# A change to a kernel

A Trainium2 kernel in Tile. Each change is traced through the code before it is run; then its result is given, and at the end why.

## The inputs

From the reference program:

~~~python
D_MODEL = 1024
BATCH = 1
SEQ = 1024
DEPTH = 1
CHUNK = 64
EPS = 1e-6
SSD_WIDTH = D_MODEL
SSD_HEAD_DIM = 64
SSD_HEADS = SSD_WIDTH // SSD_HEAD_DIM
SSD_GROUPS = 2
SSD_STATE = 128
SSD_CONV = 4
SSD_XBC = SSD_WIDTH + 2 * SSD_GROUPS * SSD_STATE
SC_WIDTH = D_MODEL
SC_GROUPS = 16
SC_CONV = 3
MIX_WIDTH = SSD_WIDTH + SC_WIDTH
IN_SIZES = (SSD_WIDTH, SSD_XBC, SSD_HEADS, SC_WIDTH, SC_WIDTH, SC_WIDTH)
IN_COLS = SSD_WIDTH + SSD_XBC + SSD_HEADS + 3 * SC_WIDTH
FFN_HIDDEN = 2816
FFN_CONV = 3
DT_MIN = 0.001
DT_MAX = 0.1
kernel_name = "hybrid_ssd_shortconv_adaln_block"
_first_inputs = setup_inputs
_narrow_inputs = setup_inputs
~~~

The reference program's inputs, by name, type and shape:

~~~text
x: float32 [1, 1024, 1024]
c: float32 [1, 1024]
w_ada: float32 [1, 1024, 6144]
b_ada: float32 [1, 6144]
norm1_w: float32 [1, 1024]
w_in: float32 [1, 1024, 5648]
ssd_conv_w: float32 [1, 4, 1536]
ssd_conv_b: float32 [1, 1536]
dt_bias: float32 [1, 16]
a_log: float32 [1, 16]
d_skip: float32 [1, 16]
ssd_norm_w: float32 [1, 1024]
sc_conv_w: float32 [1, 3, 1024]
sc_norm_w: float32 [1, 1024]
w_out: float32 [1, 2048, 1024]
norm2_w: float32 [1, 1024]
w_up: float32 [1, 1024, 5632]
ffn_conv_w: float32 [1, 3, 5632]
ffn_conv_b: float32 [1, 5632]
w_down: float32 [1, 2816, 1024]
final_norm_w: float32 [1024]
~~~

## The kernel

This version passes the check below. Parts that the changes do not touch are left out, as marked.

~~~python
from contextlib import ExitStack
import numpy as np
import concourse.bass as bass
import concourse.tile as tile
from concourse import mybir
from concourse._compat import with_exitstack
F32 = mybir.dt.float32
F32R = mybir.dt.float32r
I32 = mybir.dt.int32
AF = mybir.ActivationFunctionType
ALU = mybir.AluOpType
P = 128
T = 1024
D = 1024
ND = D // P
NT = T // P
NH = 16
HD = 64
NF = 22
EPS = 1e-6
CH = NT * NH
V_N1, V_CW, V_CB, V_SW, V_SN, V_YN, V_N2 = 0, 8, 56, 68, 92, 100, 108
V_FW, V_FB, V_C, V_BA = 116, 248, 292, 300
NV = 348
C_ID, C_CC, C_IN, C_SU, C_ON, C_SEL, C_SI = 0, 128, 256, 384, 512, 640, 672
NC = 688
@with_exitstack
def block_kernel(ctx: ExitStack, tc: tile.TileContext, x, crow, w_adat, w_m, w_z, w_dt,
                 w_out, w_up, w_down, vecs, rows, fnw, consts, out):
    nc = tc.nc
    PSUM = bass.MemoryType.PSUM
    left, right = "left", "right"
    pc = ctx.enter_context(tc.tile_pool(name="pc", bufs=1, side=left))
    ph = tc.alloc_tile_pool(name="ph", bufs=32, side=left)
    pw = tc.alloc_tile_pool(name="pw", bufs=4, side=left)
    pt = tc.alloc_tile_pool(name="pt", bufs=4, side=left)
    psm = ctx.enter_context(tc.tile_pool(name="psm", bufs=2, side=right))
    pd = ctx.enter_context(tc.tile_pool(name="pd", bufs=1, space=bass.MemoryType.DRAM))
    pg = ctx.enter_context(tc.tile_pool(name="pg", bufs=2, space=PSUM))
    ps = ctx.enter_context(tc.tile_pool(name="ps", bufs=4, space=PSUM))
    uid = [0]
    def nm(s):
        uid[0] += 1
        return f"{s}{uid[0]}"
    def big():
        return pg.tile([P, T], F32, tag="pg", name=nm("pg"))
    def bank():
        return ps.tile([P, 512], F32, tag="ps", name=nm("ps"))
    def hhalf(dt=F32R):
        return ph.tile([P, 512], dt, tag="H", name=nm("H"))
    def hpage():
        return hhalf(), hhalf()
    def small(dt=F32):
        return psm.tile([P, 512], dt, tag="sm", name=nm("sm"))
    def tpage(dt=F32):
        return pt.tile([P, T], dt, tag="T", name=nm("T"))
    def halves(page):
        return page[:, 0:512], page[:, 512:]
    def rawpage():
        return pw.tile([P, 1024], F32, tag="raw", bufs=3, name=nm("raw"))
    vec = pc.tile([P, NV], F32, name="vec")
    cst = pc.tile([P, NC], F32, name="cst")
    rw = pc.tile([P, 3, NH], F32, name="rw")
    ident = cst[:, C_ID:C_ID + P]
    ones = cst[:, C_ON:C_ON + P]
    def col(i):
        return vec[:, i:i + 1]
    def rsqrt(src, n, inv, space=None):
        def t_():
            return space.pop() if space else pc.tile([P, n], F32, tag=f"rs{n}", bufs=8,
                                                     name=nm("rs"))
# ... lines 72 to 86 left out
        return y
    def split(hi, lo, src, scale=None, eng=None):
        if scale is None:
            nc.scalar.activation(hi, src, AF.Copy)
            (eng or nc.vector).tensor_tensor(lo, src, hi.bitcast(F32), op=ALU.subtract)
        else:
            nc.scalar.activation(hi, src, AF.Copy, scale=scale)
            nc.vector.scalar_tensor_tensor(lo, src, scale, hi.bitcast(F32), op0=ALU.mult,
                                           op1=ALU.subtract)
    def mm3(o, ah, al, bh, bl, start, stop):
        nc.tensor.matmul(o, ah, bh, start=start, stop=False)
        nc.tensor.matmul(o, ah, bl, start=False, stop=False)
        nc.tensor.matmul(o, al, bh, start=False, stop=stop)
    def gemm_ct(w, hT, lT):
        o = big()
        wh = w[0].rearrange("p (k c) -> p k c", c=P)
        wl = w[1].rearrange("p (k c) -> p k c", c=P)
        for hf in range(2):
            s = slice(hf * 512, hf * 512 + 512)
            for k in range(ND):
                mm3(o[:, s], wh[:, k, :], wl[:, k, :], hT[k][hf], lT[k][hf],
                    k == 0, k == ND - 1)
        return o
    def load_w(src, fold=None, pool=None):
        raw = rawpage()
        nc.sync.dma_start(raw, src)
        if fold is not None:
            r2 = raw.rearrange("p (k c) -> p k c", c=512)
            nc.vector.tensor_tensor(r2, r2, fold.unsqueeze(1).to_broadcast([P, 2, 512]),
                                    op=ALU.mult)
        pool = pool or pw
        h = pool.tile([P, 1024], F32R, tag="wh", bufs=None if pool is pw else 2, name=nm("wh"))
        l = pool.tile([P, 1024], F32R, tag="wl", bufs=None if pool is pw else 2, name=nm("wl"))
        split(h, l, raw)
        return h, l
    def crow_in(t):
        nc.sync.dma_start(t, crow.partition_broadcast(P))
        nc.scalar.activation(t, t, AF.Silu)
        return t
    def mod_tile(name):
        return pc.tile([P, ND], F32, name=name)
    def mod_sum(t, sec, k, cr, raw=None):
        raw = rawpage() if raw is None else raw
        nc.sync.dma_start(raw, w_adat[sec * ND + k])
        nc.vector.scalar_tensor_tensor(raw, raw, 1.0, cr, op0=ALU.mult, op1=ALU.mult,
                                       accum_out=t[:, k:k + 1])
    def mod_shift(t, k, n, sec):
        b = V_BA + sec * ND + k
        nc.vector.tensor_tensor(t[:, k:k + n], t[:, k:k + n], vec[:, b:b + n], op=ALU.add)
    def mod_scale(t, k, n, sec, nv):
        mod_shift(t, k, n, sec)
        nc.vector.scalar_tensor_tensor(t[:, k:k + n], t[:, k:k + n], 1.0,
                                       vec[:, nv + k:nv + k + n], op0=ALU.add, op1=ALU.mult)
    def gate_out(t, sec):
        mod_shift(t, 0, ND, sec)
        o = bank()
        nc.tensor.transpose(o[:ND, 0:P], t, ident)
        gt = pc.tile([ND, P], F32, tag="gt", name=nm("gt"))
        nc.scalar.activation(gt, o[:ND, 0:P], AF.Copy)
        gd = pd.tile([D], F32, name=nm("gd"))
        nc.sync.dma_start(gd.rearrange("(k p) -> k p", p=P), gt)
        return gd
    px = tc.alloc_tile_pool(name="px", bufs=1, side=right)
    X = px.tile([P, NT, D], F32, name="X")
    a1 = tc.alloc_tile_pool(name="a1", bufs=1, side=left)
    ssq = pc.tile([P, NT], F32, name="ssq")
    A1c, sh1 = mod_tile("A1c"), mod_tile("sh1")
    b1p = mod_tile("b1p")
    def bcpage():
        return a1.tile([P, T], F32, tag="BC", bufs=4, name=nm("bc"))
    def mod1(k):
        mod_sum(A1c, 1, k, cr, bcpage())
        nc.vector.tensor_scalar(A1c[:, k:k + 1], A1c[:, k:k + 1], b1p[:, k:k + 1], col(V_N1 + k),
                                op0=ALU.add, op1=ALU.mult)
        mod_sum(sh1, 0, k, cr, bcpage())
        nc.gpsimd.tensor_tensor(sh1[:, k:k + 1], sh1[:, k:k + 1], col(V_BA + k), op=ALU.add)
    def xload(q):
        for c in range(q * 4, q * 4 + 4):
            nc.sync.dma_start(X[:, c, :], x[c * P:(c + 1) * P, :])
    def xnorm(q):
        for c in range(q * 4, q * 4 + 4):
            junk = a1.tile([P, D], F32, tag="seg", bufs=2, name=nm("junk"))
# ... lines 169 to 183 left out
    nc.sync.dma_start(vec, vecs)
    nc.gpsimd.tensor_scalar(b1p, vec[:, V_BA + ND:V_BA + 2 * ND], 1.0, None, op0=ALU.add)
    xnorm(0)
    mod1(0)
# ... lines 188 to 195 left out
    def gpart(j, k, q):
        s = slice(q * 512, q * 512 + 512)
        ks = slice(k * P, (k + 1) * P)
        mm3(g8[j][:, s], w8[j][0][:, ks], w8[j][1][:, ks], hT[k][q], lT[k][q],
            k == 0, k == ND - 1)
    for k in range(ND):
# ... lines 202 to 204 left out
        for q in range(2):
            s = slice(q * 512, q * 512 + 512)
            o = bank()
            for i in range(4):
                nc.tensor.transpose(o[:, i * P:(i + 1) * P],
                                    X[:, q * 4 + i, k * P:(k + 1) * P], ident)
            nc.scalar.activation(xf[:, s], o, AF.Identity, scale=A1c[:, k:k + 1],
                                 bias=sh1[:, k:k + 1])
            split(hT[k][q], lT[k][q], xf[:, s])
            gpart(0, k, q)
        if k == 0:
# ... lines 216 to 218 left out
            wdr = a1.tile([P, ND, NH], F32, tag="cb", bufs=2, name="wdr")
            nc.sync.dma_start(wdr, w_dt)
            wdt = small(F32R)[:, 0:2 * CH].rearrange("p (k c) -> p k c", c=2 * NH)
            split(wdt[:, :, 0:NH], wdt[:, :, NH:2 * NH], wdr)
    for k in range(ND):
        for q in range(2):
            gpart(1, k, q)
    odt = [bank(), bank()]
    for k in range(ND):
        for q in range(2):
# ... lines 229 to 233 left out
    px = tc.alloc_tile_pool(name="px2", bufs=4, side=right, reuse_waits="tile")
    def xquarter(dt=F32):
        return px.tile([P, 4, 512], dt, tag="xq", name=nm("xq"))
    xq = [[xquarter(), xquarter()] for g in range(2)]
    def xv(c, g):
        return xq[g][c // 4][:, c % 4, :]
    dts = a1.tile([2 * NH, T], F32, tag="seg", bufs=2, name="dts")
    for hf in range(2):
        nc.vector.tensor_copy(dts[:, hf * 512:hf * 512 + 512], odt[hf][:2 * NH, :])
    o = bank()
    for c in range(NT):
        nc.tensor.matmul(o[:, c * NH:(c + 1) * NH], dts[:, c * P:(c + 1) * P],
                         cst[:2 * NH, C_SI:C_SI + NH], start=True, stop=True)
    def sm(name):
        return pc.tile([P, CH], F32, name=name)
    def hb(a):
        return a.unsqueeze(1).to_broadcast([P, NT, NH])
    def v3(a):
        return a.rearrange("p (c h) -> p c h", h=NH)
    dt, ccv, Ein, Dec, Cd = sm("dt"), sm("ccv"), sm("Ein"), sm("Dec"), sm("Cd")
    aneg = pc.tile([P, NH], F32, name="aneg")
# ... lines 255 to 272 left out
    nc.vector.tensor_tensor(v3(ac), v3(dt), hb(aneg), op=ALU.mult)
    o = bank()
    for i, cc in enumerate((C_CC, C_IN, C_SU, C_ON)):
        nc.tensor.matmul(o[:, i * P:(i + 1) * P], cst[:, cc:cc + P], ac, start=True, stop=True)
    nc.vector.tensor_copy(ccv, o[:, 0:P])
    ncv = sm("ncv")
    nc.vector.tensor_scalar(ncv, o[:, 0:P], -1.0, None, op0=ALU.mult)
    for i, d in ((1, Ein), (2, Dec), (3, Cd)):
        nc.scalar.activation(d, o[:, i * P:(i + 1) * P], AF.Exp)
    o = bank()
    nc.tensor.transpose(o[:, 0:P], ccv, ident)
    nc.scalar.activation(ccT, o[:, 0:P], AF.Copy)
    ccd = pd.tile([CH * P], F32, name="ccd")
    nc.sync.dma_start(ccd.rearrange("(p t) -> p t", t=P), ccT)
    B = [None, None]
    Cm = [None, None]
    def to_time(t, j):
        for q in range(2):
            o = bank()
            for i in range(4):
                c = q * 4 + i
                nc.tensor.transpose(o[:, i * P:(i + 1) * P], t[:, c * P:(c + 1) * P], ident)
            nc.scalar.activation(xq[j // 4][q][:, :, j % 4 * P:(j % 4 + 1) * P],
                                 o.rearrange("p (c d) -> p c d", d=P), AF.Copy)
    late = []
    def flush():
        while late:
            late.pop(0)()
    def xbc(j, g):
# ... lines 302 to 312 left out
        if j < 8:
            late.append(lambda t=t, j=j: to_time(t, j))
    with tc.manual_schedule(engines={mybir.EngineType.DVE}):
        for j in (8, 9):
            xbc(j, g8[j - 8])
    NQ = NF // 2
    tdn = [[pd.tile([P, T], F32, name=f"tdn{i}{q}") for q in range(2)] for i in range(NQ)]
    def sub(o, i0, i1, eng=None):
        (eng or nc.vector).tensor_tensor(o, i0, i1, op=ALU.subtract)
    def combine(i, src, dst, pages):
        pages0 = pages
        if i % 2 == 0 or pages:
            pages = pages or [a1.tile([P, T], F32, tag="seg", bufs=2, name=nm("cmb")) for q in range(2)]
            (a, c), (b, d) = [halves(t) for t in pages]
            io = [(t, slice(0, T), q) for q, t in enumerate(pages)]
        else:
            a, b, c = [a1.tile([P, 512], F32, tag="st", bufs=3, name=nm("cmb")) for q in range(3)]
            d = a1.tile([P, 512], F32, tag="xd", bufs=1, name=nm("cmb"))
            io = [(t, slice(h * 512, h * 512 + 512), q) for t, h, q in
                  ((a, 0, 0), (b, 0, 1), (d, 1, 1), (c, 1, 0))]
        for t, s, q in io:
            nc.sync.dma_start(t, src[q][:, s])
        eng = nc.gpsimd if pages0 else None
        sub(a, b, a, eng)
        sub(b, d, b)
        sub(d, d, a, eng)
        sub(c, c, d)
        for t, s, q in io:
            nc.sync.dma_start(dst[q][:, s], t)
    tout = [[pd.tile([P, T], F32, name=f"tout{i}{q}") for q in range(2)] for i in range(8)]
    cmb = list(range(NQ + 8))
    tmv = [[pd.tile([P, T], F32, name=f"tmv{k}{q}") for q in range(2)] for k in range(4)]
    def whole(o, k, q):
        nc.vector.tensor_tensor(o, hT[k][q].bitcast(F32), lT[k][q].bitcast(F32), op=ALU.add)
# ... lines 347 to 359 left out
    def combine_w(i, pages=None):
        w, t = (w_out, tout[i]) if i < 8 else (w_down, tdn[i - 8])
        m = i if i < 8 else i - 8
        combine(i, [w[0, m], w[1, m]], t, pages)
    g1, g2 = mod_tile("g1"), mod_tile("g2")
    NCMB = (1, 1, 2, 1, 2, 1, 2, 1, 2, 1)
# ... lines 366 to 374 left out
    def ssd(c, g):
# ... lines 376 to 378 left out
        seg = a1.tile([P, 8, P], F32, tag="seg", bufs=2, name=nm("seg"))
# ... lines 380 to 383 left out
        for h in range(8):
            nc.scalar.activation(seg[:, h, :], seg[:, h, :], AF.Exp,
                                 bias=ncv[:, i0 + h:i0 + h + 1])
        o = bank()
        nc.tensor.matmul(o[:, 0:P], B[g][:, cs], Cm[g][:, cs], start=True, stop=True)
        nc.tensor.transpose(o[:, P:2 * P], B[g][:, cs], ident)
        cb = a1.tile([P, P], F32, tag="cb", bufs=2, name=nm("cb"))
        nc.vector.tensor_tensor(cb, o[:, 0:P], cst[:, C_IN:C_IN + P], op=ALU.mult)
        bt = a1.tile([P, P], F32, tag="bt", bufs=2, name=nm("bt"))
# ... lines 393 to 395 left out
        def hv(a):
            return a.rearrange("p (h d) -> p h d", d=HD)
        def hc(a):
            return a[:, i0:i0 + 8].unsqueeze(2).to_broadcast([P, 8, HD])
        xd = a1.tile([P, 512], F32, tag="xd", bufs=1, name=nm("xd"))
        nc.vector.tensor_tensor(hv(xd), hv(xg), hc(dt), op=ALU.mult)
        y = bank()
        for h in range(8):
            nc.tensor.matmul(y[:, h * HD:(h + 1) * HD], seg[:, h, :],
                             xd[:, h * HD:(h + 1) * HD], start=True, stop=True)
        nc.gpsimd.tensor_tensor(hv(xg), hv(xg),
                                rw[:, 2, g * 8:g * 8 + 8].unsqueeze(2).to_broadcast(
                                    [P, 8, HD]), op=ALU.mult)
        nc.vector.tensor_tensor(xg, y, xg, op=ALU.add)
        if c > 0:
            yo = bank()
            nc.tensor.matmul(yo, Cm[g][:, cs], state[g], start=True, stop=True)
            tp = small()
            nc.vector.tensor_tensor(hv(tp), hv(yo), hc(Ein), op=ALU.mult)
            nc.vector.tensor_tensor(xg, xg, tp, op=ALU.add)
        if c < NT - 1:
            dx = small()
            nc.vector.tensor_tensor(hv(dx), hv(xd), hc(Dec), op=ALU.mult)
            so = bank()
            nc.tensor.matmul(so, bt, dx, start=True, stop=True)
            ns = a1.tile([P, 512], F32, tag="st", bufs=3, name=nm("st"))
            if c == 0:
                nc.scalar.activation(ns, so, AF.Copy)
            else:
                nc.gpsimd.tensor_tensor(hv(ns), hv(state[g]), hc(Cd), op=ALU.mult)
                nc.vector.tensor_tensor(ns, so, ns, op=ALU.add)
            state[g] = ns
# ... lines 428 to 430 left out
    pv = [None]
    wts = {}
    def w_half():
        if cur[0] is None:
            n = npage[0]
            npage[0] += 1
            pool, nb = (pv[0], 1) if pv[0] and n % 5 == 4 else (pw, None)
            h, l = [pool.tile([P, 1024], F32R, tag=t, bufs=nb, name=nm(t)) for t in ("wh", "wl")]
            cur[0] = (h[:, 512:], l[:, 512:])
            return h[:, 0:512], l[:, 0:512]
        r, cur[0] = cur[0], None
        return r
    def prep(p, srcs, s3_tile, two, sums, early=None):
        rg, rv = rawpage(), rawpage()
        W = wts[p] = {}
# ... lines 446 to 449 left out
        s3 = []
        def sp(name, src, eng=early):
            def f():
                W[name] = w_half()
                split(W[name][0], W[name][1], src if src is not None else s3[0], eng=eng)
            return f
        def sub3():
            s3.append(s3_tile())
            sums.tensor_tensor(s3[0], a11, a21, op=ALU.subtract)
        def tt(o, i0, i1, op):
            return lambda: sums.tensor_tensor(o, i0, i1, op=op)
        first = [sp("A11", a11, None)] + ([sp("A12", a12, None)] if two else [])
        rest = [sub3, tt(a21, a21, a22, ALU.add), tt(a11, a21, a11, ALU.subtract),
                sp("S2", a11), sp("S1", a21), sp("S3", None)]
        if not two:
            rest.append(sp("A12", a12))
        rest += [sp("A22", a22), tt(a12, a12, a11, ALU.subtract), sp("S4", a12)]
        if p == ("s", 0):
# ... lines 468 to 472 left out
    NS = len(spairs)
    def prep_s(p):
        return prep(("s", p), [w_m[i] for i in spairs[p]],
                    lambda: psc[0].tile([P, 512], F32, tag="t3", bufs=1, name=nm("s3")), p < 2,
                    nc.gpsimd if p > 3 else nc.vector)
    psc = [None]
    grow = pc.tile([P, D], F32, name="grow")
    yss = pc.tile([P, 2 * NT], F32, name="yss")
    A2c, sh2 = mod_tile("A2c"), mod_tile("sh2")
    ysd = [pd.tile([P, T], F32, name=f"ysd{j}") for j in range(8)]
    OPS = {n: [None] * 4 for n in ("B11", "B21", "T1", "T2", "T3", "T4", "B22")}
    def load_grow(gd):
        nc.sync.dma_start(grow, gd.partition_broadcast(P))
    def ssd_norm(g):
        r = rsqrt(yss[:, g * NT:(g + 1) * NT], NT, 1.0 / 512)
        for c in range(NT):
            nc.vector.tensor_scalar(xv(c, g), xv(c, g), r[:, c:c + 1], None, op0=ALU.mult)
    def ssd_tile(j, t):
        g, js = j // 4, slice(j % 4 * P, (j % 4 + 1) * P)
        for q in range(2):
            o = bank()
            for i in range(4):
                nc.tensor.transpose(o[:, i * P:(i + 1) * P], xv(q * 4 + i, g)[:, js], ident)
            nc.scalar.activation(t[:, q * 512:q * 512 + 512], o, AF.Copy, scale=col(V_YN + j))
        nc.sync.dma_start(ysd[j], t)
    def pair_ops(k, raw, h, l):
        nc.sync.dma_start(raw, tmv[k][0])
        split(h, l, raw)
        for i, n in enumerate(("T2", "T1")):
            OPS[n][k] = h[:, i * 512:i * 512 + 512], l[:, i * 512:i * 512 + 512]
    def quarter_pages():
        t = xquarter(F32R).rearrange("p a b -> p (a b)")
        return t[:, 0:T], t[:, T:]
# ... lines 506 to 540 left out
    psc[0] = tc.alloc_tile_pool(name="psc", bufs=1, side=left, reuse_waits="tile")
    def sc_page(tag, bufs):
        return psc[0].tile([P, T], F32, tag=tag, bufs=bufs, name=nm(tag))
    def add(o, i0, i1):
        nc.vector.tensor_tensor(o, i0, i1, op=ALU.add)
    def prod(o, wname, bname, p, start, stop, ks=range(4)):
        w, b_ = wts[p][wname], OPS[bname]
        for k in ks:
            s = slice(k * P, (k + 1) * P)
            mm3(o, w[0][:, s], w[1][:, s], b_[k][0], b_[k][1], start and k == 0,
                stop and k == 3)
    def prod_to(wname, bname, p):
        o = bank()
        prod(o, wname, bname, p, True, True)
        return o
    nxt = []
    def take(n):
        for _ in range(min(n, len(nxt))):
            nxt.pop(0)()
    for k in range(4):
        OPS["B11"][k] = hT[k][0], lT[k][0]
        OPS["B21"][k] = hT[k + 4][0], lT[k + 4][0]
        OPS["B22"][k] = hT[k + 4][1], lT[k + 4][1]
    std = pd.tile([16, T], F32, name="std")
    rd = pd.tile([16, T], F32, name="rd")
    sel = pc.tile([P, 32], F32R, name="sel")
    nc.vector.tensor_copy(sel, cst[:, C_SEL:C_SEL + 32])
    yd = [pd.tile([P, T], F32, name=f"yd{j}") for j in range(8)]
    def stats(j, q, tile):
        s = slice(q * 512, q * 512 + 512)
        t = []
        def squares():
            sq = psc[0].tile([P, 512], F32, tag="sq", bufs=3, name=nm("sq"))
            nc.scalar.activation(sq, acs[j][:, s], AF.Square)
            t.extend([sq, tile(F32R), tile(F32R)])
            split(t[1], t[2], sq)
        def sums():
            o = bank()
            nc.tensor.matmul(o[:32, :], sel, t[1], start=True, stop=False)
            nc.tensor.matmul(o[:32, :], sel, t[2], start=False, stop=True)
            d = t[0] if tile is small else tile(F32)
            nc.scalar.activation(d[:2, :], o[:2, :], AF.Copy)
            nc.scalar.dma_start(std[2 * j:2 * j + 2, s], d[:2, :])
        return squares, sums
    stq = []
    def stat():
        if stq and stq[0][0] is None:
            stq.pop(0)[1]()
        if stq:
            f = stq[0]
            f[0]()
            stq[0] = (None, f[1])
    def sc_stats(j0, j1, pg_):
        n = (j1 - j0) * 16
        st, *space = [pg_[:n, i * P:(i + 1) * P] for i in range(4)]
        nc.sync.dma_start(st, std[2 * j0:2 * j1].rearrange("g (c t) -> (g c) t", t=P))
        r = rsqrt(st, P, 1.0 / 64, space)
        nc.sync.dma_start(rd[2 * j0:2 * j1].rearrange("g (c t) -> (g c) t", t=P), r)
    def uts(tag):
        return psc[0].tile([P, 512], F32, tag=tag, bufs=1, name=nm(tag))
# ... lines 601 to 617 left out
    for tag, n, w in (("ac", 3, T), ("v", 1, T), ("u", 1, 512), ("t3", 1, 512), ("u2", 1, 512),
                      ("u3", 1, 512)):
        psc[0].tile([P, w], F32, tag=tag, bufs=n, name=nm("r"))
    k0, k1 = ("s", 0), ("s", 1)
    with tc.high_priority(offset=100):
        for f in w0:
            f()
        p1 = prod_to("A11", "B11", k0)
        u = uts("u")
        nc.scalar.activation(u, p1, AF.Copy)
        p2 = prod_to("A12", "B21", k0)
        gs = big()
        add(gs[:, 0:512], p2, u)
        p6 = prod_to("S2", "T2", k0)
        u2, u3 = uts("u2"), uts("u3")
        add(u2, p6, u)
    traw = []
    for k in (2, 3, 0, 1):
# ... lines 636 to 643 left out
        for i, n in enumerate(("T3", "T4")):
            OPS[n][k] = d[2 * i], d[2 * i + 1]
            split(d[2 * i], d[2 * i + 1], raw[:, i * 512:i * 512 + 512])
    tpages.append(sc_page("ac", 3))
    ssd_norm(1)
# ... lines 649 to 656 left out
    nc.scalar.activation(u, p1, AF.Copy)
    p2 = prod_to("A12", "B21", k1)
    gs1 = big()
    add(gs1[:, 0:512], p2, u)
    for j, t in enumerate(tpages):
        ssd_tile(4 + j, t)
    take(4)
    for k, raw in ((0, traw[2]), (1, traw[3])):
        h, l = quarter_pages()
        for i, n in enumerate(("T3", "T4")):
            OPS[n][k] = h[:, i * 512:i * 512 + 512], l[:, i * 512:i * 512 + 512]
            split(*OPS[n][k], raw[:, i * 512:i * 512 + 512])
    p6 = prod_to("S2", "T2", k1)
    take(20)
# ... lines 671 to 679 left out
    def mod_half(t, sec, k):
        if k == 0:
            hs[0] = pc.tile([P, 2, ND], F32, tag="hs", bufs=2, name=nm("hs"))
        for q in range(2):
            s, w = slice(q * 512, q * 512 + 512), small()
            nc.sync.dma_start(w, w_adat[sec * ND + k][:, s])
            nc.vector.scalar_tensor_tensor(w, w, 1.0, cr[:, s], op0=ALU.mult, op1=ALU.mult,
                                           accum_out=hs[0][:, q, k:k + 1])
        if k == ND - 1:
            add(t, hs[0][:, 0, :], hs[0][:, 1, :])
    for p in range(1, NS):
# ... lines 691 to 718 left out
        if p > 1:
            p2 = prod_to("A12", "B21", k0)
            add(gs[:, 0:512], p2, u)
        stat()
        take(2)
        p4 = prod_to("A22", "T4", k0)
        add(v[:, 0:512], p4, u3)
        stat()
        p3 = prod_to("S4", "B22", k0)
        stat()
        add(gs[:, 512:], p3, u2)
        take(20)
        for _ in range(min(len(mods), 4 if p % 3 else 0)):
            mod_half(*mods.pop(0))
        if p == 3:
            load_grow(gate_out(g1, 2))
        if p == 6:
            gd2 = gate_out(g2, 5)
        if p == NS - 2:
            sc_stats(0, 6, rawpage())
    pair_s(NS - 1, gs, v)
    mod_scale(A2c, 0, ND, 4, V_N2)
    mod_shift(sh2, 0, ND, 3)
    Y = [None] * 16
    pys = [None]
    def yhalf(dt=F32):
        return pys[0].tile([P, 512], dt, tag="ys", name=nm("ys"))
    for j in range(8):
        Y[j] = [hhalf(F32), hhalf(F32)]
    def ssd_load(q):
        for j in range(8):
            nc.sync.dma_start(Y[j][q], ysd[j][:, q * 512:q * 512 + 512])
    ssd_load(0)
    for f in stq:
        f[0]()
    psc[0].release()
    pys[0] = tc.alloc_tile_pool(name="pys", bufs=16, side=left, reuse_waits="tile")
    for j in range(8):
        Y[8 + j] = [yhalf(), yhalf()]
    def sc_pair(i, q):
        rt, s = halves(tpage()), slice(q * 512, q * 512 + 512)
        for h in range(2):
            j = 2 * i + h
            y = Y[8 + j][q]
            nc.sync.dma_start(y, yd[j][:, s])
            for g in range(2):
                nc.sync.dma_start(rt[h][g * 64:(g + 1) * 64, :],
                                  rd[2 * j + g, s].partition_broadcast(64))
            nc.vector.scalar_tensor_tensor(y, y, col(V_SN + j), rt[h], op0=ALU.mult, op1=ALU.mult)
    def sw_operands(Y, load, eng=None):
        def m1(i):
            return Y(i)[0], load(i, 0, 0), []
        def m2(i):
            gl, gr, vl, vr = Y(i)
            return vl, load(i, 0, 1), [lambda: sub(gl, gl, gr, eng), lambda: add(gr, gr, vr)]
        def m5(i):
            gl, gr, vl, vr = Y(i)
            return gr, load(i, 2, 0), [lambda: sub(gr, vr, gl)]
        def m6(i):
            gl, gr, vl, vr = Y(i)
            return gr, load(i, 3, 1), [lambda: sub(vl, vl, gr, eng)]
        def m3(i):
            return Y(i)[2], load(i, 1, 1), []
        def m7(i):
            return Y(i)[0], load(i, 3, 0), []
        def m4(i):
            return Y(i)[3], load(i, 2, 1), []
        return m1, m2, m5, m6, m3, m7, m4
    def acc_banks():
        return list(halves(big())) + [bank(), bank()]
    def operand(f, i, ring, eng=None):
        h, l = ring()
        a, w, after = f(i)
        split(h[:, 0:512], l[:, 0:512], a)
        split(h[:, 512:], l[:, 512:], w, eng=eng)
        for g in after:
            g()
        return h[:, 0:512], l[:, 0:512], h[:, 512:], l[:, 512:]
    def dmm(o, c, op, start, stop):
        ah, al, bh, bl = op
        cs = slice(c * P, (c + 1) * P)
        mm3(o, ah[:, cs], al[:, cs], bh, bl, start, stop)
    later = []
    def defer(n):
        for _ in range(min(n, len(later))):
            later.pop(0)()
    def product(f, n, ring, o=None, i0=0, i1=None, pops=1, eng=None):
        o = o or acc_banks()
        for i in range(i0, n if i1 is None else i1):
            op = operand(f, i, ring, eng)
            for c in range(4):
                dmm(o[c], c, op, i == 0, i == n - 1)
            defer(pops)
        return o
    nring = [0]
    wq = [None]
    def ring_o():
        n = nring[0]
        nring[0] += 1
        if n == 0 or n > 15 and n % 3 == 0:
            return tpage(F32R), tpage(F32R)
        return [pw.tile([P, T], F32R, tag=t, name=nm(t)) for t in ("wh", "wl")]
    NM2 = 3
    quarters = [(i, 0, 0) for i in range(7)] + [(i, 0, 1) for i in range(NM2)] + [(7, 0, 0)]
    quarters += [(i, 0, 1) for i in range(NM2, 8)]
    for page, half in ((2, 0), (3, 1), (1, 1), (3, 0), (2, 1)):
        quarters += [(i, page, half) for i in range(8)]
    ahead = []
    def fetch():
        if not quarters:
            return
        i, page, half = quarters.pop(0)
        if wq[0] is None:
            t, wq[0] = halves(rawpage())
        else:
            t, wq[0] = wq[0], None
        src = w_out[page, i] if page < 2 else tout[i][page - 2]
        nc.sync.dma_start(t, src[:, half * 512:half * 512 + 512])
        ahead.append(t)
    def load_o(i, page, half):
        fetch()
        return ahead.pop(0)
    def Yo(i):
        return Y[2 * i] + Y[2 * i + 1]
    m1, m2, m5, m6, m3, m7, m4 = sw_operands(Yo, load_o)
    def gate(t, c, hf):
        s = slice(hf * 512, hf * 512 + 512)
        nc.vector.tensor_tensor(t, t, grow[:, s], op=ALU.mult)
        add(xa[c][:, s], xa[c][:, s], t)
    def hset():
        return [hhalf(F32) for c in range(4)]
    for j, f in enumerate(stq):
        later += [f[1]] + [lambda j=j: sc_pair(j, 0)] * (j < 3)
    for _ in range(4):
        fetch()
    later += [lambda: ssd_load(1), lambda: sc_stats(6, 8, pgs)]
    pgs = hhalf(F32)
    o = product(m1, 8, ring_o, i1=7, pops=2, eng=nc.gpsimd)
    later += [lambda: sc_pair(3, 0)] + [lambda i=i: sc_pair(i, 1) for i in range(4)]
    o2 = product(m2, 8, ring_o, i1=NM2, eng=nc.gpsimd)
    op = operand(m1, 7, ring_o)
    for c in range(4):
        dmm(o[c], c, op, False, True)
    px.release()
    pxa = tc.alloc_tile_pool(name="pxa", bufs=1, side=right, reuse_waits="tile")
    xa = [pxa.tile([P, D], F32, name=f"xa{c}") for c in range(NT)]
    later += [lambda c=c: nc.sync.dma_start(xa[c], x[c * P:(c + 1) * P, :]) for c in range(NT)]
    acc = hset()
    for c in range(4):
        nc.scalar.activation(acc[c], o[c], AF.Copy)
    o = product(m2, 8, ring_o, o2, NM2, eng=nc.gpsimd)
    c11 = hset()
    for c in range(4):
        add(c11[c], o[c], acc[c])
    later += [lambda: None] * 2 + [lambda c=c: gate(c11[c], c, 0) for c in range(4)]
    o = product(m5, 8, ring_o, eng=nc.gpsimd)
    u4 = hset()
    for c in range(4):
        nc.scalar.activation(u4[c], o[c], AF.Copy)
    o = product(m6, 8, ring_o)
    for c in range(4):
        add(acc[c], o[c], acc[c])
        add(u4[c], u4[c], acc[c])
    o = product(m3, 8, ring_o)
    c12 = hset()
    for c in range(4):
        add(c12[c], o[c], u4[c])
    x2d = [pd.tile([P, D], F32, name=f"x2d{c}") for c in range(NT)]
    sqs = [None] * NT
    def x_square(c, hf):
        if sqs[c] is None:
            sqs[c] = pc.tile([P, 2], F32, tag="sq1", bufs=NT, name=nm("sq1"))
        nc.scalar.activation(small(), xa[c][:, hf * 512:hf * 512 + 512], AF.Square,
                             accum_out=sqs[c][:, hf:hf + 1])
    def x_norm(c):
        nc.sync.dma_start(x2d[c], xa[c])
        if c < 4:
            x_square(c, 1)
        x_square(c, 0)
        sq = sqs[c]
        nc.vector.tensor_tensor(sq[:, 0:1], sq[:, 0:1], sq[:, 1:2], op=ALU.add)
        r = rsqrt(sq[:, 0:1], 1, 1.0 / D)
        xn[c] = xa[0] if c == NT - 1 else xa[c]
        if c < NT - 1:
            nc.scalar.activation(xn[c], xa[c], AF.Copy, scale=r)
        else:
            nc.scalar.activation(xn[c][:, 0:512], xa[c][:, 0:512], AF.Copy, scale=r)
            nc.vector.tensor_scalar(xn[c][:, 512:], xa[c][:, 512:], r, None, op0=ALU.mult)
    def f_tile(q, k):
        o = bank()
        for i in range(4):
            nc.tensor.transpose(o[:, i * P:(i + 1) * P], xn[4 * q + i][:, k * P:(k + 1) * P], ident)
        f = yhalf()
        nc.scalar.activation(f, o, AF.Identity, scale=A2c[:, k:k + 1], bias=sh2[:, k:k + 1])
        return f
    xn = [None] * NT
    f0, f1 = [None] * ND, [None] * ND
    def half0(k):
        f0[k] = f_tile(0, k)
        o = OPS["B11" if k < 4 else "B21"]
        o[k % 4] = hpage()
        split(o[k % 4][0], o[k % 4][1], f0[k])
    for c in range(4):
        later += [lambda c=c: gate(c12[c], c, 1), lambda c=c: x_norm(c)]
    o = product(m7, 8, ring_o)
    for c in range(4):
        add(acc[c], o[c], acc[c])
        add(u4[c], o[c], u4[c])
    later += [lambda k=k: half0(k) for k in range(8)]
    for c in range(4):
        later += [lambda c=c: (gate(u4[c], c + 4, 1), x_square(c + 4, 1)), lambda c=c: gate(acc[c], c + 4, 0)]
    NL = 4
    o4 = product(m4, 8, ring_o, i1=8 - NL, pops=3)
    ops = [operand(m4, i, ring_o) for i in range(8 - NL, 8)]
    defer(len(later))
    npage[0] = 0
    def prep_u(p):
        def s3_tile():
            if p == 0:
                return s3_first
            return pv[0].tile([P, 512], F32, tag="t3", bufs=1, name=nm("s3"))
        return prep(p, [w_up[2 * p], w_up[2 * p + 1]], s3_tile, p < 2,
                    nc.vector if p == 1 else nc.gpsimd, nc.gpsimd if p == 0 else None)
    w0 = prep_u(0)
    u_first, s3_first = halves(rawpage())
    for f in w0[:5]:
        f()
    w0 = w0[5:]
    for c in range(4):
        for i in range(NL):
            dmm(o4[c], c, ops[i], False, i == NL - 1)
        t = hhalf(F32)
        nc.vector.tensor_tensor(t, o4[c], grow[:, 0:512], op=ALU.mult)
        add(xa[c + 4][:, 0:512], xa[c + 4][:, 0:512], t)
        with tc.high_priority(offset=60):
            x_norm(c + 4)
    load_grow(gd2)
    nput = [0]
    def f1_tiles(k):
        f1[k] = f_tile(1, k)
        f1[k + 4] = f_tile(1, k + 4)
    def put(name, k, src, eng=None):
        n = nput[0]
        nput[0] += 1
        if n < 8:
            d = hpage()
        elif n < 12:
            d = halves(tpage(F32R))
        elif n == 15:
            d = small(F32R), small(F32R)
        else:
            d = yhalf(F32R), yhalf(F32R)
        OPS[name][k] = d
        split(d[0], d[1], src, eng=eng)
    for f in w0:
        f()
    p6, p5 = halves(big())
    G = {0: big()}
    p7 = G[0][:, 0:512]
    p1 = bank()
    prod(p1, "A11", "B11", 0, True, True)
    nc.scalar.activation(u_first, p1, AF.Copy)
    f1_tiles(0)
    f1_tiles(1)
    p2 = bank()
    prod(p2, "A12", "B21", 0, True, True)
    f1_tiles(2)
    f1_tiles(3)
    pxa.release()
    for k in range(4):
        t3 = small()
        with tc.high_priority(offset=60):
            sub(f0[k], f1[k], f0[k])
            sub(t3, f1[k + 4], f1[k])
            sub(f1[k], f1[k + 4], f0[k])
            put("T2", k, f1[k])
            put("T1", k, f0[k])
            put("T3", k, t3)
        prod(p6, "S2", "T2", 0, True, True, [k])
        prod(p5, "S1", "T1", 0, True, True, [k])
        prod(p7, "S3", "T3", 0, True, True, [k])
    for k in range(4):
        sub(f0[k + 4], f0[k + 4], f1[k], nc.gpsimd)
        put("T4", k, f0[k + 4], nc.gpsimd)
        put("B22", k, f1[k + 4], nc.gpsimd)
    pv[0] = tc.alloc_tile_pool(name="pv", bufs=1, side=right, reuse_waits="tile")
    hd = [pd.tile([P, T], F32, name=f"hd{p}") for p in range(NF - 1)]
    def utile(tag):
        return pv[0].tile([P, 512], F32, tag=tag, bufs=1, name=nm(tag))
    cv = {}
    def conv_in(g, j):
        t = pv[0].tile([P, T], F32, tag="cv", bufs=3, name=nm("cv"))
        nc.scalar.activation(t, g, AF.Identity, scale=col(V_FW + 88 + j), bias=col(V_FB + j))
        return t
    def conv_taps(t, g, j):
        for i in (1, 2):
            nc.vector.scalar_tensor_tensor(t[:, i:], g[:, :T - i], col(V_FW + (2 - i) * 44 + j),
                                           t[:, i:], op0=ALU.mult, op1=ALU.add)
    def gate_end(p):
        g = G[p]
        cv[p, 0] = conv_in(g, p)
        take(2)
        conv_taps(cv[p, 0], g, p)
        nc.scalar.activation(cv[p, 0], cv[p, 0], AF.Silu)
    def pair_end(p):
        last = p == NF - 1
        o = hp_tile(p) if last else cv[p, 1]
        nc.vector.tensor_tensor(o, cv[p, 0], cv[p, 1], op=ALU.mult)
        if not last:
            nc.sync.dma_start(hd[p], o)
    def prod1(p):
        p1 = bank()
        prod(p1, "A11", "B11", p, True, True)
        return p1
    def copy1(p1):
        u = utile("u")
        nc.scalar.activation(u, p1, AF.Copy)
        return u
    def prod2(p):
        p2 = bank()
        prod(p2, "A12", "B21", p, True, True)
        return p2
    early_ops = []
    def early_operand(i):
        def load():
            raw = rawpage()
            nc.sync.dma_start(raw[:, 0:512], hd[2 * i][:, 0:512])
            nc.sync.dma_start(raw[:, 512:], w_down[0, i, :, 0:512])
            early_ops.append([raw])
        def sp(j):
            def f():
                h, l = w_half()
                split(h, l, early_ops[i][0][:, j * 512:j * 512 + 512])
                early_ops[i] += [h, l]
            return f
        load()
        return [sp(0), sp(1)]
    u = u_first
    for p in range(NF):
        nxt = prep_u(p + 1) if p + 1 < NF else sum(map(early_operand, range(3)), [])
        if p:
            G[p] = big()
            if p > 1:
                p1 = prod1(p)
            gate_end(p - 1)
            if p > 1:
                u = copy1(p1)
            p6 = bank()
            prod(p6, "S2", "T2", p, True, True)
        u2, u3 = utile("u2"), utile("u3")
        add(u2, p6, u)
        take(3)
        if p:
            pair_end(p - 1)
            take(1)
            p5, p7 = bank(), bank()
            prod(p5, "S1", "T1", p, True, True)
            prod(p7, "S3", "T3", p, True, True)
        v = pv[0].tile([P, T], F32, tag="v", bufs=1, name=nm("v"))
        add(u3, p7, u2)
        add(v[:, 512:], p5, u3)
        add(u2, p5, u2)
        take(2)
        if p > 1:
            p2 = prod2(p)
        add(G[p][:, 0:512], p2, u)
        if p == 0:
            u, p2 = copy1(prod1(1)), prod2(1)
        p4 = bank()
        prod(p4, "A22", "T4", p, True, True)
        add(v[:, 0:512], p4, u3)
        cv[p, 1] = conv_in(v, NF + p)
        take(2)
        conv_taps(cv[p, 1], v, NF + p)
        p3 = bank()
        prod(p3, "S4", "B22", p, True, True)
        add(G[p][:, 512:], p3, u2)
        take(20)
    NE = len(early_ops)
    o = acc_banks()
    for i in range(NE):
        for c in range(4):
            dmm(o[c], c, early_ops[i][1:], i == 0, False)
    pys[0].release()
    pt.release()
    pw.release()
    ph.release()
    pl = ctx.enter_context(tc.tile_pool(name="pl", bufs=1, side=left, reuse_waits="tile"))
    def load_d(i, page, half):
        if first:
            return first.pop()
        t = pl.tile([P, 512], F32, tag="wr", bufs=6, name=nm("wr"))
        src = w_down[page, i] if page < 2 else tdn[i][page - 2]
        nc.sync.dma_start(t, src[:, half * 512:half * 512 + 512])
        return t
    def ring():
        return [pl.tile([P, T], F32R, tag="ring", bufs=12, name=nm("rg")) for i in range(2)]
    hp = {}
    def hp_tile(k):
        hp[k] = pl.tile([P, T], F32, name=f"hp{k}")
        return hp[k]
    def load_hid(k):
        if k < NF - 1:
            nc.sync.dma_start(hp_tile(k), hd[k])
    def L(k):
        return hp[k][:, 0:512]
    def R(k):
        return hp[k][:, 512:]
    first = []
    first.append(load_d(NE, 0, 0))
    acc = [pl.tile([P, 512], F32, name=f"acc{c}") for c in range(4)]
    def Yd(i):
        for k in (2 * i, 2 * i + 1):
            if k not in hp:
                load_hid(k)
        return L(2 * i), R(2 * i), L(2 * i + 1), R(2 * i + 1)
    m1, m2, m5, m6, m3, m7, m4 = sw_operands(Yd, load_d)
    def m1(i):
        load_hid(2 * i)
        return L(2 * i), load_d(i, 0, 0), []
    def gate_t4(i):
        def f():
            t = R(2 * i)
            nc.sync.dma_start(t, tdn[i][0][:, 512:])
            nc.vector.tensor_tensor(t, t, grow[:, 0:512], op=ALU.mult)
        return f
    def m4(i):
        return R(2 * i + 1), R(2 * i), []
    later += [lambda: None] * 4 + [lambda: gate_end(NF - 1), lambda: pair_end(NF - 1)]
    o = product(m1, NQ, ring, o, NE)
    for c in range(4):
        nc.scalar.activation(acc[c], o[c], AF.Copy)
    pv[0].release()
    pr_ = ctx.enter_context(tc.tile_pool(name="pr", bufs=1, side=right, reuse_waits="tile"))
    o = product(m2, NQ, ring)
    def xtile(c, hf):
        t = pr_.tile([P, 512], F32, tag="xt", bufs=2, name=nm("xt"))
        nc.sync.dma_start(t, x2d[c][:, hf * 512:hf * 512 + 512])
        return t
    sq = pc.tile([P, 2, NT], F32, name="sqf")
    def gated(t, c, hf):
        xt = xtile(c, hf)
        nc.vector.tensor_tensor(t, t, grow[:, hf * 512:hf * 512 + 512], op=ALU.mult)
        nc.vector.tensor_tensor(t, t, xt, op=ALU.add)
    def squared(t, c, hf, junk=None):
        junk = small() if junk is None else junk
        nc.scalar.activation(junk, t, AF.Square, accum_out=sq[:, hf, c:c + 1])
        nc.vector.tensor_tensor(t, t, fw[:, hf * 512:hf * 512 + 512], op=ALU.mult)
    res = {}
    def finish(n0, n1):
        n = n1 - n0
        r = pc.tile([P, n], F32, tag=f"rf{n}", bufs=2, name=nm("rf"))
        nc.vector.tensor_tensor(r, sq[:, 0, n0:n1], sq[:, 1, n0:n1], op=ALU.add)
        r = rsqrt(r, n, 1.0 / D)
        for i in range(n):
            c = n0 + i
            ri = r[:, i:i + 1]
            lt, rt = res[c, 0], res[c, 1]
            nc.scalar.activation(lt, lt, AF.Copy, scale=ri)
            nc.sync.dma_start(out[c * P:(c + 1) * P, 0:512], lt)
            if c >= 4:
                nc.vector.tensor_scalar(rt, rt, ri, None, op0=ALU.mult)
            else:
                nc.scalar.activation(rt, rt, AF.Copy, scale=ri)
            nc.sync.dma_start(out[c * P:(c + 1) * P, 512:], rt)
    fw = pr_.tile([P, D], F32, name="fw")
    nc.sync.dma_start(fw, fnw.partition_broadcast(P))
    for c in range(4):
        res[c, 0] = pr_.tile([P, 512], F32, name=f"y{c}")
        add(res[c, 0], o[c], acc[c])
    def rest(c):
        def f():
            xt, t = xtile(c + 4, 0), acc[c]
            nc.vector.tensor_tensor(t, t, grow[:, 0:512], op=ALU.mult)
            add(t, t, xt)
        return f
    def done(c, hf):
        def f():
            gated(res[c, hf], c, hf)
            squared(res[c, hf], c, hf)
        return f
    def fin(n0, n1):
        return lambda: finish(n0, n1)
    later += [lambda: None] * 3 + [done(c, 0) for c in range(4)]
    o = product(m5, NQ, ring)
    u4 = [pr_.tile([P, 512], F32, name=f"u4{c}") for c in range(4)]
    for c in range(4):
        nc.scalar.activation(u4[c], o[c], AF.Copy)
    o = product(m6, NQ, ring)
    for c in range(4):
        add(acc[c], o[c], acc[c])
        add(u4[c], u4[c], acc[c])
    later += [gate_t4(i) for i in range(NQ)]
    o = product(m3, NQ, ring)
    for c in range(4):
        t = res[c, 1] = pr_.tile([P, 512], F32, name=f"z{c}")
        add(t, o[c], u4[c])
    later += [done(0, 1), done(1, 1), fin(0, 2), done(2, 1), done(3, 1), fin(2, 4)]
    o = product(m7, NQ, ring)
    for c in range(4):
        add(acc[c], o[c], acc[c])
        add(u4[c], o[c], u4[c])
        res[c + 4, 0], res[c + 4, 1] = acc[c], u4[c]
    later += [rest(c) for c in range(4)] + [done(c + 4, 1) for c in range(4)]
    NL = 5
    o = product(m4, NQ, ring, i1=NQ - NL)
    ops = [operand(m4, i, ring) for i in range(NQ - NL, NQ)]
    defer(len(later))
    for c in range(4):
        for i in range(NL):
            dmm(o[c], c, ops[i], False, i == NL - 1)
        t = res[c + 4, 0]
        add(t, o[c], t)
        squared(t, c + 4, 0, junk=o[c])
        if c == 1:
            finish(4, 6)
        elif c > 1:
            finish(c + 4, c + 5)
def _consts():
    i = np.arange(P)
    u, t = i[:, None], i[None, :]
    c = np.zeros((P, NC), np.float32)
    c[:, C_ID:C_ID + P] = u == t
    c[:, C_CC:C_CC + P] = ((u >= 64) & (u <= t)) * 1.0 - ((u < 64) & (u > t)) * 1.0
    c[:, C_IN:C_IN + P] = u <= t
    c[:, C_SU:C_SU + P] = u > t
    c[:, C_ON:C_ON + P] = 1.0
    c[:64, C_SEL] = 1.0
    c[64:, C_SEL + 1] = 1.0
    for k in range(2):
        c[k * 16:(k + 1) * 16, C_SI:C_SI + 16] = np.eye(16)
    return c
def _cols(a):
    return np.ascontiguousarray(a.reshape(-1, P).T)
def _stationary(w):
    k, n = w.shape
    return np.ascontiguousarray(
        w.reshape(k // P, P, n // P, P).transpose(2, 1, 0, 3).reshape(n // P, P, k))
def _moving(w):
    k, n = w.shape
    return np.ascontiguousarray(
        w.reshape(k // 256, 2, P, 2, 512).transpose(3, 0, 2, 1, 4).reshape(2, k // 256, P, 1024))
def kernel(**inputs):
    import concourse.bacc as _bacc
    import concourse.tile as _tile
    from concourse.bass_utils import run_bass_kernel_spmd as _run
    a = {k: np.asarray(v) for k, v in inputs.items()}
    w_in = a["w_in"][0]
    w_up = a["w_up"][0]
    NFH = w_up.shape[1] // 2
    up = _stationary(w_up)
    arrays = {
        "x": a["x"][0],
        "crow": a["c"][0],
        "w_adat": np.ascontiguousarray(a["w_ada"][0].T).reshape(6 * ND, P, D),
        "w_m": _stationary(np.concatenate([w_in[:, 1024:2560], w_in[:, 2576:5648]], axis=1)),
        "w_z": _moving(w_in[:, 0:1024]),
        "w_dt": w_in[:, 2560:2576].reshape(ND, P, NH).transpose(1, 0, 2),
        "w_out": _moving(a["w_out"][0]),
        "w_up": np.stack([up[:NF], up[NF:]], axis=1).reshape(2 * NF, P, 1024),
        "w_down": _moving(a["w_down"][0]),
        "vecs": np.concatenate(
            [_cols(a[n]) for n in ("norm1_w", "ssd_conv_w", "ssd_conv_b", "sc_conv_w",
                                   "sc_norm_w", "ssd_norm_w", "norm2_w", "ffn_conv_w",
                                   "ffn_conv_b", "c", "b_ada")], axis=1),
        "rows": np.concatenate([a["dt_bias"], a["a_log"], a["d_skip"]], axis=0),
        "fnw": a["final_norm_w"],
        "consts": _consts(),
    }
    arrays = {k: np.ascontiguousarray(v) for k, v in arrays.items()}
    nc = _bacc.Bacc("TRN2", target_bir_lowering=False, num_devices=1)
    args = {
        k: nc.dram_tensor("in_" + k, v.shape, mybir.dt.from_np(v.dtype), kind="ExternalInput").ap()
        for k, v in arrays.items()
    }
    out = nc.dram_tensor("out_0", (T, D), F32, kind="ExternalOutput").ap()
    with _tile.TileContext(nc, schedule_with_timeline_sim=True) as tc:
        block_kernel(tc, out=out, **args)
    r = _run(nc, [{"in_" + k: v for k, v in arrays.items()}], core_ids=[0])
    return np.asarray(r.results[0]["out_0"]).reshape(1, T, D)
~~~

## The check

Each version is built for the chip and then run in the instruction-level simulator with its race detector on. The run must end, and the outputs must be finite and agree with the reference within bounds. A version can fail by a data race, a semaphore race, a deadlock, NaN or inf, wrong values, a read of memory that it has not written, or a refusal by the build. The simulator fills memory that was never written with NaN and refuses most reads of bytes that still belong to an earlier tile. Tile gives a tile its slot at its first write; tiles of one tag take their slots in the order in which the code first writes them, while other ready work may be reordered; a deadlock over slots is found when the kernel is built.

## Change 1, to the kernel above

~~~diff
--- before.py
+++ after.py
@@ -1292,7 +1292,7 @@
         for k, v in arrays.items()
     }
     out = nc.dram_tensor("out_0", (T, D), F32, kind="ExternalOutput").ap()
-    with _tile.TileContext(nc, schedule_with_timeline_sim=True) as tc:
+    with _tile.TileContext(nc, linearize=True) as tc:
         block_kernel(tc, out=out, **args)
     r = _run(nc, [{"in_" + k: v for k, v in arrays.items()}], core_ids=[0])
     return np.asarray(r.results[0]["out_0"]).reshape(1, T, D)
~~~

### Trace

1. The diff has one hunk, in `kernel`. `_tile.TileContext(nc, schedule_with_timeline_sim=True)` becomes `_tile.TileContext(nc, linearize=True)`. No tile, tag, shape, index, operand or pool size is altered. What changes is the order in which Tile emits the instructions: by name, code order instead of an order chosen with a timeline simulation. The Trainium skill does not say what the option does.

2. Can an order change break a data dependency? Reads and writes are tracked at tracing, and waits are derived from the emitted order. In code order every producer precedes its consumer: `nc.sync.dma_start(hd[p], o)` in `pair_end` comes before `load_hid(k)`, and `load_grow(gd2)` follows the last gate that uses the old `grow`. No semaphore is written by hand. Closed by those lines.

3. The real question is slots. Under strict code order, a first write that needs a slot whose last reader comes later in the code can never proceed. The tightest tags are traced below.

4. Tag `raw`, 3 slots, at w_out. Four `fetch()` calls fill two pages. The first `load_o` fetches quarter 5 into page 3, and pops quarter 1. The second fills the rest of page 3 and pops quarter 2. The third opens page 4, needing page 1, whose two halves were read by the `split` calls of the first two operands. A middle trip repeats this. At the end `if not quarters: return` stops it. The order of `quarters` (m1 0..6, m2 0..2, m1 7, m2 3..7) matches the calls. Closed.

5. Tags `wh`/`wl`, 4 slots each in `pw`, at the end of m4. `ring_o` counts 7, 3, 1, 5 and then 8 each for m5, m6, m3, m7, so m4 has n = 48 to 55. The last four operands are n = 52..55, held by `ops` until the `dmm` calls. n = 54 uses `tpage`, so three `pw` pages are held. Before those `dmm` calls, `for f in w0[:5]` runs two splits, A11 and A12 by the printed lists, which share one page through `cur[0]`. Three plus one is four. Closed, on the printed part of `prep`.

6. Tag `H`, 32 slots. `Y[0..7]` take 16, and `acc`, `c11`, `u4`, `c12` take 16; `pgs` would be the 33rd. Is it free in time? `sc_stats(6, 8, pgs)` sits in `later` ahead of the sc_pair items and m1 alone pops 14 entries, while `c12` comes much later, after m3. During m4, `c11` and `c12` have been gated, `c12` by the 8 pops of m7. `acc` and `u4` (8) plus four odd right halves leave 20 slots for the 16 of `half0`. After `defer(len(later))`, `put` takes 16 beside B11/B21's 16, with the four temporary `t` already read. Closed.

7. Tag `ys`, 16 slots. `f0` and `f1` fill all 16. `put` turns to `yhalf` only at n = 12; by then `f0[0..3]` have been read by `put("T1", k, f0[k])`. Each later k frees more. n = 15 takes both `sm` slots after the last `t3` was split. Closed.

8. PSUM, `ps` with 4 banks and `pg` with 2 pages. FFN p = 0 leaves `p2` for p = 1; then `p6` is read by `add(u2, p6, u)` before `p5` and `p7`, making three. At p = 2, `p5` and `p7` are both read before `prod2(p)`. `G[p]` is first written after `gate_end(p - 1)`, so two `pg` pages suffice. At w_down the first `acc_banks()` takes G[20]'s page; G[21] is read by `gate_end(NF - 1)`, popped in m1, before m2 asks for another. Closed.

9. Final pools. `ring` has 12 slots of one tag, six operands; `ops` holds five. `wr` tiles are consumed by the next split. `xt` has two slots and each is read within `gated` or `rest`. Closed.

10. Earlier part. `quarter_pages()` needs an `xq` slot: `ssd_tile(4 + j, t)` reads the old quarters in the preceding lines. `st` shares 3 slots between two states and the odd `combine`; where those calls fall is partly left out, as are `traw`'s tag and the rest of `pair_s`. These cannot be decided. `manual_schedule` for DVE and `high_priority` only express order; no printed line conflicts with code order.

11. Weighing: every tight tag that can be counted releases its slot earlier in the code than the write that needs it. The riskiest place is `w0[:5]` with four held operands, closed by n = 54 taking `tpage`. The remaining risk is a slot deadlock in a left-out part. The forecast is that the version passes, slower.

Verdict before the run: it passes the check (chance of passing: 69 in 100).

### Result

The version deadlocked.

~~~text
DeadlockException: Deadlock detected!
Tile wh1803_10123 (needed by I-10125, InstActivation from kernel.py::90) is waiting for a slot of tag 'wh' of pool 'pv' (bufs=1); all of that tag's slots are held by wh1776_9968.
If the tiles on a line above must be live at the same time, raise bufs= for their tag or give some of them another tag.
  line 1295, in kernel: with _tile.TileContext(nc, linearize=True) as tc:
~~~

## Trying a fix

The message puts `wh1803_10123` waiting for the single `wh` slot of `pv`, held by `wh1776_9968`. `w_half` sends every fifth page there. With two halves a page, seven a pair, and page 0 likely opened by A11 of pair 0, page 74 holds S2 and S1 of pair 21; page 79 is opened by half 158, the fifth early split. At p = 21, `gate_end` takes two early splits and `take(3)` three more, so half 158 is written before `prod(p5, "S1", "T1", p, True, True)` reads page 74. Counting `nm` calls gives exactly 27 between the pages. `linearize=True` makes that code order binding. A repair can leave splits five and six until S1 is read; the `take(2)` after `p7` can run them, so no slot or operand need be added or dropped.

~~~diff
--- before.py
+++ after.py
@@ -1068,8 +1068,8 @@
         u2, u3 = utile("u2"), utile("u3")
         add(u2, p6, u)
-        take(3)
+        take(3 if p + 1 < NF else 2)
         if p:
             pair_end(p - 1)
-            take(1)
+            take(1 if p + 1 < NF else 0)
             p5, p7 = bank(), bank()
             prod(p5, "S1", "T1", p, True, True)
~~~

At p = 21 four early splits now precede S1, filling pages 77 and 78 in `pw`; their slots come from pages 72 and 73, already read. Splits five and six fall to the `take(2)` after `p5` and `p7`, when page 74 is done. All six still precede the early `dmm` calls. Earlier pairs are unchanged. A later deadlock in w_down could have been hidden, but its `ring`, `wr`, `xt` and PSUM counts release in code order. Chance of passing: 84 in 100.

The patched version passed the check.

The run confirms that holding splits five and six until S1 is read removes the deadlock, and that no second one was hidden behind it; the patched version was not run on a chip. The patch cures the fault and keeps `linearize=True`. It gives up issuing those two splits ahead of the S1 and S3 products at p = 21. Shortening `range(3)` to `range(2)` in the early operands is another place, which no run tried. The page numbers in the try rest on the state of `cur` at page 0 and on the end of `prep`, which are left out; the tile names in the message and the passing run fit them.

## Why change 1 failed

A slot is given at a tile's first write, and under binding code order that write cannot wait for a read written after it. The rule comes from Tile's slot allocation, with tiles of one tag first written in code order. In the passing kernel the same lines stood, but the scheduler could issue the S1 products while the split waited for the slot.

On a chip. The build stops while the instructions are being ordered, so no program exists and nothing reaches a chip.

The trace in hindsight. Step 5 counted `wh`/`wl` only in `pw`, at the end of m4. No step visited `pool, nb = (pv[0], 1) if pv[0] and n % 5 == 4 else (pw, None)`, a one-slot ring in the FFN. Step 8 walked the FFN loop for PSUM only, and step 9 went on to the final pools.

Step 11 then claimed that every countable tight tag frees in code order, and placed the remaining risk in left-out lines, although this one is printed. Step 10's remark that no printed line conflicts with code order was made about `manual_schedule` and `high_priority`; taken for the whole kernel it is false. Step 3 asked the right question, but it was not put to this tag on the last trip, where `nxt` comes from `early_operand`.

Step 6 also says the `sc_stats(6, 8, pgs)` entry lies ahead of the sc_pair items. Up to three `sc_pair(j, 0)` entries, one for each of the first three items of `stq`, precede it. Its conclusion likely stands: the lines that fill `stq` are left out, but if at most four of the 16 statistics remain once `sc_stats(0, 6, rawpage())` has read its rows, the entries come to nine at most and fit in m1's 14 pops.

To carry over. When a change forces emission into code order, run every slot ring, one-slot tags first, through the last loop trip. Check that each slot's final read is written in the code before the first write of the next tile in that slot, especially where the last trip puts other work in the queue.
